# A change to a kernel

A Trainium2 kernel in raw Bass for eight cores. Each change is traced through the code before it is run; then its result is given, and at the end why.

## The inputs

From the reference program:

~~~python
D_MODEL = 1024
BATCH = 8
SEQ = 2048
DEPTH = 1
DEC_BATCH = 128
DEC_SEQ = 4
PLE_DIM = 256
D_SG = D_MODEL
SG_HEADS = 4
SG_HEAD_DIM = D_SG // SG_HEADS
CHUNK = 128
D_LRU = D_MODEL
LRU_BLOCKS = 8
LRU_BLOCK_DIM = D_LRU // LRU_BLOCKS
CONV_WIDTH = 4
LRU_C = 8.0
EPS = 1e-6
D_IN = 3 * D_SG + 2 * D_LRU
def setup_inputs(seed: int = 0) -> dict:
    key = jax.random.key(seed)
    ks = jax.random.split(key, 32)
    f32 = jnp.float32
    def nrm(k, shape, scale):
        return jax.random.normal(k, shape, f32) * scale
    a0 = jax.random.uniform(ks[20], (DEPTH, D_LRU), f32, 0.9, 0.999)
    s0 = a0 ** (1.0 / LRU_C)
    lru_lambda = jnp.log(s0) - jnp.log1p(-s0)
    return {
        'x_prompt': nrm(ks[0], (BATCH, SEQ, D_MODEL), 1.0),
        'x_sample': nrm(ks[1], (DEC_BATCH, DEC_SEQ, D_MODEL), 1.0),
        'p_prompt': nrm(ks[2], (DEPTH, BATCH, SEQ, PLE_DIM), 1.0),
        'p_sample': nrm(ks[3], (DEPTH, DEC_BATCH, DEC_SEQ, PLE_DIM), 1.0),
        'state_conv': nrm(ks[4], (DEPTH, DEC_BATCH, CONV_WIDTH - 1, D_LRU), 1.0),
        'state_lru': nrm(ks[5], (DEPTH, DEC_BATCH, D_LRU), 0.5),
        'norm_pre': 1.0 + nrm(ks[6], (DEPTH, D_MODEL), 0.05),
        'w_in': nrm(ks[7], (DEPTH, D_MODEL, D_IN), D_MODEL ** -0.5),
        'sg_norm': 1.0 + nrm(ks[8], (DEPTH, D_SG), 0.05),
        'sg_w': nrm(ks[9], (DEPTH, SG_HEADS, CHUNK, CHUNK), 0.5 * CHUNK ** -0.5),
        'sg_b': 1.0 + nrm(ks[10], (DEPTH, SG_HEADS, CHUNK), 0.05),
        'conv_w': nrm(ks[11], (DEPTH, CONV_WIDTH, D_LRU), CONV_WIDTH ** -0.5),
        'conv_b': nrm(ks[12], (DEPTH, D_LRU), 0.02),
        'lru_wa': nrm(ks[13], (DEPTH, LRU_BLOCKS, LRU_BLOCK_DIM, LRU_BLOCK_DIM), LRU_BLOCK_DIM ** -0.5),
        'lru_ba': nrm(ks[14], (DEPTH, D_LRU), 0.02),
        'lru_wx': nrm(ks[15], (DEPTH, LRU_BLOCKS, LRU_BLOCK_DIM, LRU_BLOCK_DIM), LRU_BLOCK_DIM ** -0.5),
        'lru_bx': nrm(ks[16], (DEPTH, D_LRU), 0.02),
        'lru_lambda': lru_lambda,
        'w_branch_sg': nrm(ks[17], (DEPTH, D_SG, D_MODEL), D_SG ** -0.5),
        'w_branch_lru': nrm(ks[18], (DEPTH, D_LRU, D_MODEL), D_LRU ** -0.5),
        'w_merge': nrm(ks[19], (DEPTH, D_MODEL, 2 * D_MODEL), D_MODEL ** -0.5),
        'b_merge': nrm(ks[21], (DEPTH, 2 * D_MODEL), 0.02),
        'w_out': nrm(ks[22], (DEPTH, D_MODEL, D_MODEL), D_MODEL ** -0.5),
        'norm_post': 1.0 + nrm(ks[23], (DEPTH, D_MODEL), 0.05),
        'w_ple': nrm(ks[24], (DEPTH, PLE_DIM, D_MODEL), PLE_DIM ** -0.5),
        'w_ple_gate': nrm(ks[25], (DEPTH, D_MODEL, D_MODEL), D_MODEL ** -0.5),
        'b_ple_gate': nrm(ks[26], (DEPTH, D_MODEL), 0.02),
    }
~~~

## The kernel

This version passes the check below. Parts that the changes do not touch are left out, as marked.

~~~python
import contextlib
import numpy as np
import concourse.bass as bass
import concourse.mybir as mybir
from concourse.bass_utils import run_bass_kernel_spmd
F32 = mybir.dt.float32
BF16 = mybir.dt.bfloat16
AF = mybir.ActivationFunctionType
ALU = mybir.AluOpType
NCORES = 8
D = 1024
KC = 8
TPR = 2048
NSQ = 16
TSM = 64
NTOK = TPR + TSM
PLE = 256
EPS = 1e-6
NT = 17
# ... lines 20 to 22 left out
LAG = 7
NX = 7
V0, B0, C0, O0 = 0, 8, 40, 72
def rows(t):
    return 128 if t < 16 else 64
# ... lines 28 to 30 left out
def v_step(j):
    out = []
    if 1 <= j <= NT:
        out.append((0, j - 1))
    if 1 + LAG <= j <= NT + LAG:
        out.append((1, j - 1 - LAG))
    return out
NSTEP = NT + LAG + 1
V_NO = {hv: n for n, hv in enumerate(x for j in range(NSTEP) for x in v_step(j))}
def bank_plan():
    banks, before, last = {}, {}, {}
    def take(key, bs):
        banks[key] = bs
        before[key] = [last[b] for b in bs if b in last]
        before[key] = list(dict.fromkeys(before[key]))
# ... lines 46 to 82 left out
def build_nc():
# ... lines 84 to 100 left out
    norm_pre = din("norm_pre", [1, D])
    sg_norm = din("sg_norm", [1, D])
    norm_post = din("norm_post", [1, D])
    yout = dout("yout", [NTOK, D])
# ... lines 105 to 107 left out
    chunkv_o = dout("chunkv", [TSM, D])
    with contextlib.ExitStack() as es:
        def sb(name, shape, dt):
            return es.enter_context(nc.sbuf_tensor(name, list(shape), dt))
        def sem(name):
            return es.enter_context(nc.semaphore(name))
        hT = sb("hT", [128, KC, NTOK], BF16)
        zy = sb("zy", [128, KC, NT * 128], BF16)
        ylru = sb("ylru", [128, KC, NTOK], BF16)
        mg = sb("mg", [128, KC, NTOK], BF16)
        ring = sb("ring", [128, NRING, KC, 128], BF16)
        S = sb("S", [128, 8192], F32)
# ... lines 120 to 124 left out
        ones_b = sb("ones_b", [128, 128], BF16)
# ... lines 126 to 132 left out
        WTs = sb("WTs", [64, 4, 64], BF16)
        bias2 = sb("bias2", [128, 1792], BF16)
        h0T = sb("h0T", [128, 8, 16], F32)
        fin_p = sb("fin_p", [128, KC, 4], F32)
        smalls = sb("smalls", [128, 64], F32)
# ... lines 138 to 144 stand in the diff
        d_r = [sem(f"d_r{i}") for i in range(NRING)]
        d_o = sem("d_o")
        d_wab = sem("d_wab")
        d_pT = sem("d_pT")
        d_wpl = sem("d_wpl")
        d_npost = sem("d_npost")
        d_wg = [sem(f"d_wg{i}") for i in range(2)]
        d_x1T = [sem(f"d_x1T{i}") for i in range(3)]
        d_out = sem("d_out")
        d_y = [sem(f"d_y{i}") for i in range(3)]
# ... lines 155 to 160 left out
        act_nrm = sem("act_nrm")
# ... lines 162 to 172 left out
        dve_msv = sem("dve_msv")
        pool_rsv = sem("pool_rsv")
# ... lines 175 to 228 left out
        pe_G = sem("pe_G")
        pe_P = sem("pe_P")
        act_sso = sem("act_sso")
        act_x1b = sem("act_x1b")
        act_tgt = sem("act_tgt")
        dve_mso = sem("dve_mso")
        pool_rso = sem("pool_rso")
        dve_x1s = sem("dve_x1s")
        dve_x1 = sem("dve_x1")
        dve_gp = sem("dve_gp")
        dve_y = sem("dve_y")
# ... lines 240 to 257 left out
        norms = S[0:1, 4096:6144]
# ... lines 259 to 284 left out
        pT = S[:, 4096:6208].bitcast(BF16).rearrange("p (j t) -> p j t", j=2)
        wpl = S[:, 6208:7232].bitcast(BF16).rearrange("p (j n) -> p j n", j=2)
        npost = smp[:, 0:1024]
        wg = halves(hT, 0, 8192).rearrange("p (s k n) -> p s k n", s=8, k=KC)
# ... lines 289 to 291 left out
        def x1T(t): return halves(zy, 22528 + (t % 3) * 2048, 1024).rearrange("p (k t) -> p k t", k=KC)
        def tgt(t): return words(ylru, (t % 2) * 4096, 1024)
        junk_o = halves(ylru, 20480, 1024)
        def yv(t): return words(ylru, 8192 + (t % 3) * 4096, 1024)
# ... lines 296 to 304 left out
        bghi = bias2[:, 768:1792]
        def q4(ap): return ap.rearrange("p (q t) -> p q t", t=4)
        def q5(ap): return ap.rearrange("p (q t) -> p q t", t=5)
        def c5(ap): return ap.rearrange("p (c q t) -> p c q t", c=8, t=5)
        def c4(ap): return ap.rearrange("p c (q t) -> p c q t", t=4)
        def pair(key):
            b = BANKS[key][0]
# ... lines 312 to 317 stand in the diff
        def so(t): return 48 + 3 * (t % 3)
        def wait_hT(te, t):
            te.wait_ge(dve_hT if t % 2 else act_hT, t // 2 + 1)
        def wait_empty(te, key):
            for old in BEFORE[key]:
                if old == "ris":
                    te.wait_ge(act_ris, 1)
                elif old[0] == "v":
                    te.wait_ge(dve_nv, V_NO[old[1:]] + 1)
                elif old[0] == "T":
# ... lines 328 to 332 left out
        def tensor_engine():
            te = nc.tensor
            mm = te.matmul
            def wait_chunk(i):
                te.wait_ge(d_r[i % NRING], 16 * (i // NRING + 1))
            def transposes(t):
                n = rows(t)
                b = BANKS[("T", t)][0]
                wait_empty(te, ("T", t))
                te.wait_ge(dve_xn, t + 1)
                for k in range(KC):
                    i = te.transpose(bankT(b)[:, k, 0:n], xn(t)[0:n, k * 128:(k + 1) * 128], ident[0:n, 0:n])
                i.then_inc(pe_T, 1)
            def v_half(half, t):
                n = rows(t)
                b = BANKS[("v", half, t)][0]
                if t == 0:
                    for s in range(4):
                        wait_chunk(4 * half + s)
                wait_empty(te, ("v", half, t))
                wait_hT(te, t)
                for k in range(KC):
                    i = mm(psA[0:n, b, :].rearrange("p (s t) -> p s t", s=4), lhsT=hT[:, k, t * 128:t * 128 + n],
                           rhs=ring[:, 4 * half:4 * half + 4, k, :], start=(k == 0), stop=(k == KC - 1))
                i.then_inc(pe_v, 1)
            def proj(key, i, src, done):
# ... lines 359 to 362 left out
                for h in range(2):
                    c0 = l0(u) + h * 512
                    for k in range(KC):
                        m = mm(psA[:, BANKS[key][h], :], lhsT=ring[:, i % NRING, k, :], rhs=src[:, k, c0:c0 + 512],
# ... lines 367 to 369 left out
            def proj_s(b, j, i, src):
                for k in range(KC):
                    m = mm(psA[:, b, j * 64:(j + 1) * 64], lhsT=ring[:, i % NRING, k, :], rhs=src[:, k, TPR:NTOK],
                           start=(k == 0), stop=(k == KC - 1))
                return m
            def spatial(u):
                c, head = u // 2, u // 4
                wait_empty(te, ("s", u))
                for h in range(2):
                    b = BANKS[("s", u)][h]
                    mm(psA[:, b, :].rearrange("p (j t) -> p j t", j=4), lhsT=ones_b[:],
                       rhs=bhi[:, head:head + 1, :].broadcast_to([128, 4, 128]), start=True, stop=False, skip_group_check=True)
                    for j in range(4):
                        t = (l0(u) + h * 512) // 128 + j
                        i = mm(psA[:, b, j * 128:(j + 1) * 128], lhsT=zy[:, c, t * 128:(t + 1) * 128], rhs=WT[:, head, :],
                               start=False, stop=True, skip_group_check=True)
                i.then_inc(pe_s, 1)
            def gates_ri(u):
                c = u // 2
                te.wait_ge(dve_xcb, u + 1)
                for key, w, done in ((("r", u), 0, pe_r), (("i", u), 1, pe_i)):
                    wait_empty(te, key)
                    for h in range(2):
                        i = mm(psA[:, BANKS[key][h], :], lhsT=wab[:, w, c, :], rhs=xcb(u)[:, h * 512:(h + 1) * 512], start=True, stop=True)
                    i.then_inc(done, 1)
            def samples(c):
# ... lines 396 to 398 left out
                for j, kind in enumerate(("xl", "gl", "u", "g")):
                    proj_s(b, j, chunk(kind, c), hT)
                mm(psA[:, b, 256:320], lhsT=ones_b[:], rhs=bshi[:, head, :], start=True, stop=False)
                mm(psA[:, b, 256:320], lhsT=zy[0:64, c, 2048:2176], rhs=WTs[:, head, :], start=False, stop=True).then_inc(pe_sm, 1)
            def warm_up(n):
                for i in range(n):
                    mm(psA[:, 1, :].rearrange("p (j t) -> p j t", j=4), lhsT=ident[:], rhs=ident[:, None, :].broadcast_to([128, 4, 128]),
# ... lines 406 to 431 stand in the diff
            for c in range(KC):
                a, b = 2 * c, 2 * c + 1
                proj(("xl", a), chunk("xl", c), hT, pe_xl)
                proj(("xl", b), chunk("xl", c), hT, pe_xl)
                proj(("u", a), chunk("u", c), hT, None)
                if c == 0:
                    te.wait_ge(dve_nv, 2 * NT)
# ... lines 439 to 462 left out
            for c in range(KC):
# ... lines 464 to 474 left out
                if c == 0:
                    wait_empty(te, "ris")
                    te.wait_ge(dve_xcbs, 1)
                    for w in range(2):
                        for cc in range(KC):
                            i = mm(psA[:, BANKS["ris"][w], cc * 64:(cc + 1) * 64], lhsT=wab[:, w, cc, :], rhs=xcb_s[:, cc * 64:(cc + 1) * 64],
# ... lines 481 to 490 left out
            def out_proj(t):
                n = rows(t)
                if t < 2:
                    wait_empty(te, ("O", t))
                else:
                    te.wait_ge(dve_x1s, t - 1)
# ... lines 497 to 503 left out
                for hf in range(2):
                    for k in range(KC):
                        i = mm(psA[0:n, pair_o(t) + hf, :].rearrange("p (s t) -> p s t", s=4), lhsT=mg[:, k, t * 128:t * 128 + n],
                               rhs=ring[:, o0 + 4 * hf:o0 + 4 * hf + 4, k, :], start=(k == 0), stop=(k == KC - 1))
                i.then_inc(pe_o, 1)
            def gate(t):
# ... lines 510 to 527 stand in the diff
                for hf in range(2):
                    if t == 0 and hf == 0:
# ... lines 530 to 539 stand in the diff
            out_proj(2)
            ple(0)
            out_proj(3)
            for t in range(NT - 1):
                gate(t)
                if t:
                    ple(t)
                if t + 4 < NT:
                    out_proj(t + 4)
            ple(NT - 1)
            gate(NT - 1)
# ... lines 551 to 558 stand in the diff
                n = rows(t)
                act(out=junk_x(t)[0:n, :], in_=xt(t)[0:n, :], func=AF.Square,
                    accum_out=smalls[0:n, sx(t):sx(t) + 1])._wait_ge(d_x[t % NX], 16 * (t // NX + 1)).then_inc(act_ssx, 1)
            def copy_hT(t):
                n = rows(t)
                b = BANKS[("T", t)][0]
                act(out=hT[:, :, t * 128:t * 128 + n], in_=bankT(b)[:, :, 0:n], func=AF.Copy)._wait_ge(pe_T, t + 1).then_inc(act_hT, 1)
            def square_v(half, t):
                n = rows(t)
                no = V_NO[(half, t)]
                b = BANKS[("v", half, t)][0]
                se.wait_ge(pe_v, no + 1)
                for hh in range(2):
                    act(out=junk_v(no)[0:n, hh * 256:(hh + 1) * 256], in_=psA[0:n, b, hh * 256:(hh + 1) * 256], func=AF.Square,
                        accum_out=smalls[0:n, sv(no) + hh:sv(no) + hh + 1]).then_inc(act_ssv, 1)
            def setup():
                se.wait_ge(d_pv, 16)
                act(out=cct[:, 0:8], in_=pv[:, 56:64], func=AF.Exp, scale=-1.0).then_inc(act_cct, 1)
                act(out=cct[:, 8:16], in_=cct[:, 0:8], func=AF.Ln, bias=1.0)._wait_ge(act_cct, 1).then_inc(act_cct, 1)
            act(out=junk_x(3)[:, 0:2], in_=nhalf[:], func=AF.Square)._wait_ge(dve_const, 1)
            square_x(0)
            act(out=npre, in_=psA[:, 2:4, :].rearrange("p a b -> p (a b)"), func=AF.Copy)._wait_ge(pe_nrm, 1).then_inc(act_nrm, 1)
            act(out=nsg, in_=psA[:, 4:6, :].rearrange("p a b -> p (a b)"), func=AF.Copy)._wait_ge(pe_nrm, 2).then_inc(act_nrm, 1)
            square_x(1)
# ... lines 583 to 596 stand in the diff
                c = u // 2
                if u >= 2:
                    se.wait_ge(dve_ysg, u - 1)
                act(out=xlb(u)[:, 3:1027], in_=pair(("xl", u)), func=AF.Copy)._wait_ge(pe_xl, u + 1)
                i = act(out=xc(u), in_=pair(("xl", u)), func=AF.Identity, scale=CW(3, c), bias=CB(c))
# ... lines 602 to 604 left out
            def copy_s(u):
                if u % 2 == 0:
                    se.wait_ge(dve_halo, u // 2 + 1)
                se.wait_ge(dve_conv, 3 * u + 3)
                act(out=xlb(u)[:, 3:1027], in_=pair(("s", u)), func=AF.Copy)._wait_ge(pe_s, u + 1).then_inc(act_s, 1)
            def exp_a(u):
                c = u // 2
                act(out=ab(u), in_=ab(u), func=AF.Exp, scale=SA(c), bias=SA(c))._wait_ge(act_r, u + 1).then_inc(act_a, 1)
            def square_a(u):
                if u >= 2:
                    se.wait_ge(dve_ylru, u - 1)
                act(out=wb(u), in_=ab(u), func=AF.Square)._wait_ge(act_a, u + 1).then_inc(act_sq, 1)
            def mult(u):
                act(out=wb(u), in_=wb(u), func=AF.Sqrt, scale=-0.25, bias=0.25)._wait_ge(act_sq, u + 1).then_inc(act_mult, 1)
            def silu_gl(u):
                if u >= 3:
                    se.wait_ge(dve_ylru, u - 2)
                act(out=p_(u), in_=pair(("gl", u)), func=AF.Silu)._wait_ge(pe_gl, u + 1).then_inc(act_gl, 1)
            def tanh_ri(u):
                c = u // 2
                if u >= 3:
                    se.wait_ge(dve_scan, u - 2)
                act(out=ab(u), in_=pair(("r", u)), func=AF.Tanh, scale=0.5, bias=HBA(c))._wait_ge(pe_r, u + 1).then_inc(act_r, 1)
                act(out=bt(u), in_=pair(("i", u)), func=AF.Tanh, scale=0.5, bias=HBX(c))._wait_ge(pe_i, u + 1).then_inc(act_i, 1)
            def silu_g(u):
                if u:
                    se.wait_ge(dve_ysg, u)
                act(out=sgv, in_=pair(("g", u)), func=AF.Silu)._wait_ge(pe_g, u + 1).then_inc(act_g, 1)
            def samples(c):
                b = BANKS[("sm", c)][0]
                ps = psA[:, b, 0:320].rearrange("p (j t) -> p j t", j=5)
                if c:
                    se.wait_ge(dve_ysgs, c)
# ... lines 638 to 640 left out
            se.wait_ge(dve_set, 7)
# ... lines 642 to 669 left out
            def tanh_m(v):
                c = v // 2
                if v >= 2:
                    se.wait_ge(dve_mg, v - 1)
                elif v == 1:
                    se.wait_ge(dve_scan, NU - 1)
                act(out=ta(v), in_=pair(("ma", v)), func=AF.Tanh, scale=0.5, bias=HBMA(c))._wait_ge(pe_ma, v + 1).then_inc(act_ma, 1)
                act(out=tb(v), in_=pair(("mb", v)), func=AF.Tanh, scale=0.5, bias=HBMB(c))._wait_ge(pe_mb, v + 1).then_inc(act_mb, 1)
            def sample_gates(c):
                b = BANKS[("smg", c)][0]
                if c == 0:
                    se.wait_ge(dve_ylru, NU)
                if c >= 2:
                    se.wait_ge(dve_mgs, c - 1)
                act(out=tsg[:, c % 2, 0, :], in_=psA[:, b, 0:64], func=AF.Tanh, scale=0.5, bias=HBMA(c))._wait_ge(pe_smg, c + 1)
                act(out=tsg[:, c % 2, 1, :], in_=psA[:, b, 64:128], func=AF.Tanh, scale=0.5, bias=HBMB(c)).then_inc(act_smg, 1)
            def sample_recurrence():
                b = BANKS["ris"][0]
                se.wait_ge(pe_ris, 1)
                se.wait_ge(dve_a5, 1)
                for c in range(KC):
                    act(out=tr_s[:, c, :], in_=psA[:, b, c * 64:(c + 1) * 64], func=AF.Tanh, scale=0.5, bias=HBA(c))
                    i = act(out=ti_s[:, c, :], in_=psA[:, b + 1, c * 64:(c + 1) * 64], func=AF.Tanh, scale=0.5, bias=HBX(c))
                i.then_inc(act_ris, 1)
                se.wait_ge(act_ris, 1)
                for c in range(KC):
                    i = act(out=c5(a5)[:, c, :, 1:5], in_=q4(tr_s[:, c, :]), func=AF.Exp, scale=SA(c), bias=SA(c))
                i.then_inc(act_ws, 1)
                act(out=q4(w_s), in_=q5(a5)[:, :, 1:5], func=AF.Square)._wait_ge(act_ws, 1).then_inc(act_ws, 1)
                act(out=w_s, in_=w_s, func=AF.Sqrt, scale=-0.25, bias=0.25)._wait_ge(act_ws, 2).then_inc(act_ws, 1)
# ... lines 700 to 705 left out
            def square_o(t):
                n = rows(t)
                se.wait_ge(pe_o, t + 1)
                if t:
                    se.wait_ge(act_sso, t)
                o2 = psA[0:n, pair_o(t):pair_o(t) + 2, :].rearrange("p a b -> p (a b)")
                act(out=junk_o[0:n, :], in_=o2, func=AF.Square, accum_out=smalls[0:n, so(t):so(t) + 1]).then_inc(act_sso, 1)
            def cast_x1(t):
                n = rows(t)
                if t >= 3:
                    se.wait_ge(d_x1T[t % 3], 16 * (t // 3))
                act(out=x1b(t)[0:n, :], in_=x1(t)[0:n, :], func=AF.Copy)._wait_ge(dve_x1, t + 1).then_inc(act_x1b, 1)
            def tanh_g(t):
# ... lines 719 to 725 stand in the diff
            cast_x1(0)
            cast_x1(1)
            for t in range(NT - 1):
                if t + 2 < NT:
                    square_o(t + 2)
# ... lines 731 to 739 stand in the diff
            tsc = ve.tensor_scalar
            tt = ve.tensor_tensor
            copy = ve.tensor_copy
            ve.memset(nhalf[:], -0.5)
            ve.memset(one_f[:], 1.0)
            ve.memset(ones_b[:], 1.0).then_inc(dve_const, 1)
            ve.memset(bias2[:], 0.0).then_inc(dve_zero, 1)
            def ms_x(t):
                n = rows(t)
                c0 = sx(t)
                tsc(out=smalls[0:n, c0 + 1:c0 + 2], in0=smalls[0:n, c0:c0 + 1], scalar1=1.0 / D, scalar2=EPS, op0=ALU.mult,
                    op1=ALU.add)._wait_ge(act_ssx, t + 1).then_inc(dve_msx, 1)
            def norm_x(t):
                n = rows(t)
                if t == 0:
                    ve.wait_ge(act_nrm, 1)
                if t >= 3:
                    ve.wait_ge(pe_T, t - 2)
                stt(out=xn(t)[0:n, :], in0=xt(t)[0:n, :], scalar=smalls[0:n, sx(t) + 2:sx(t) + 3], in1=npre[0:n, :], op0=ALU.mult,
                    op1=ALU.mult)._wait_ge(pool_rsx, t + 1).then_inc(dve_xn, 1)
            def copy_hT(t):
                n = rows(t)
                b = BANKS[("T", t)][0]
                copy(out=hT[:, :, t * 128:t * 128 + n], in_=bankT(b)[:, :, 0:n])._wait_ge(pe_T, t + 1).then_inc(dve_hT, 1)
            def ms_v(half, t):
                n = rows(t)
                no = V_NO[(half, t)]
                c0 = sv(no)
                tsc(out=smalls[0:n, c0 + 2:c0 + 4], in0=smalls[0:n, c0:c0 + 2], scalar1=1.0 / 256, scalar2=EPS, op0=ALU.mult,
                    op1=ALU.add)._wait_ge(act_ssv, 2 * no + 2).then_inc(dve_msv, 1)
            def norm_v(half, t):
                n = rows(t)
                no = V_NO[(half, t)]
                b = BANKS[("v", half, t)][0]
                if no == 0:
                    ve.wait_ge(act_nrm, 2)
                ve.wait_ge(pool_rsv, no + 1)
                for hh in range(2):
                    ch = half * 4 + hh * 2
                    if t < 16:
                        dst = zy[0:n, ch:ch + 2, t * 128:(t + 1) * 128]
                    else:
                        dst = zf[0:n, ch * 128:(ch + 2) * 128].rearrange("p (c t) -> p c t", c=2)
                    i = stt(out=dst, in0=psA[0:n, b, hh * 256:(hh + 1) * 256].rearrange("p (c t) -> p c t", c=2),
                            scalar=smalls[0:n, sv(no) + 4 + hh:sv(no) + 5 + hh],
                            in1=nsg[0:n, ch * 128:(ch + 2) * 128].rearrange("p (c t) -> p c t", c=2), op0=ALU.mult, op1=ALU.mult)
                i.then_inc(dve_nv, 1)
                if t == 16:
                    copy(out=zy[0:n, half * 4:half * 4 + 4, 2048:2176],
                         in_=zf[0:n, half * 512:(half + 1) * 512].rearrange("p (c t) -> p c t", c=4))._wait_ge(dve_nv, no + 1).then_inc(dve_zs, 1)
            def setup_rows():
                ve.wait_ge(d_rows, 16)
                ve.wait_ge(pool_mask, 3)
                ve.wait_ge(dve_zero, 1)
                copy(out=bias2[0:2, :], in_=rows_f[0:2, :]).then_inc(dve_set, 1)
                copy(out=rows_t[0:2, :], in_=bias2[0:2, :])._wait_ge(dve_set, 1).then_inc(dve_set, 1)
                stt(out=bias2[0:2, :], in0=rows_t[0:2, :], scalar=negm[:, 0:1], in1=rows_f[0:2, :], op0=ALU.mult, op1=ALU.add)._wait_ge(dve_set, 2).then_inc(dve_set, 1)
                ve.memset(xlb(0)[:, 0:3], 0.0)._wait_ge(dve_set, 3).then_inc(dve_set, 1)
            def setup():
                ve.wait_ge(d_small, 16 * 4)
                ve.wait_ge(pool_mask, 5)
                copy(out=WT[:], in_=sgw_f).then_inc(dve_set, 1)
                copy(out=WTs[:], in_=sgws_f[0:64]).then_inc(dve_set, 1)
                copy(out=xls7[:, :, :, 0:3], in_=sconvT.rearrange("p (c q j) -> p c q j", c=8, j=3))
                ve.wait_ge(act_cct, 2)
# ... lines 805 to 829 stand in the diff
                c = u // 2
                for j in range(3):
                    if u % 2 and j == 1:
                        times_u(u - 1)
                    i = stt(out=xc(u), in0=xlb(u)[:, j:j + 1024], scalar=CW(j, c), in1=xc(u), op0=ALU.mult, op1=ALU.add)
# ... lines 835 to 839 left out
                if u >= 2:
                    ve.wait_ge(pe_i, u - 1)
                copy(out=xcb(u), in_=xc(u))._wait_ge(dve_conv, 3 * u + 3).then_inc(dve_xcb, 1)
            def halo(u):
# ... lines 844 to 846 left out
                ve.wait_ge(dve_halo, c + 1)
            def times_u(u):
                tt(out=xlb(u)[:, 3:1027], in0=xlb(u)[:, 3:1027], in1=pair(("u", u)), op=ALU.mult)._wait_ge(act_s, u + 1).then_inc(dve_us, 1)
            def recur(u):
                c = u // 2
                ve.wait_ge(act_mult, u + 1)
                tt(out=bt(u), in0=wb(u), in1=bt(u), op=ALU.mult)._wait_ge(dve_ix, u + 1).then_inc(dve_bt, 1)
                init = 0.0 if u % 2 == 0 else wb(u - 1)[:, 1023:1024]
                ve.tensor_tensor_scan(out=wb(u), data0=ab(u), data1=bt(u), initial=init, op0=ALU.mult,
                                      op1=ALU.add)._wait_ge(dve_bt, u + 1).then_inc(dve_scan, 1)
                if u == 4:
                    ve.wait_ge(d_out, 16)
                tt(out=ylru[:, c, l0(u):l0(u) + 1024], in0=wb(u), in1=p_(u), op=ALU.mult)._wait_ge(dve_scan, u + 1).then_inc(dve_ylru, 1)
                if u % 2:
                    copy(out=fin_p[:, c, 3:4], in_=wb(u)[:, 1023:1024]).then_inc(dve_fin, 1)
            def gate_x(u):
                stt(out=bt(u), in0=bt(u), scalar=1.0, in1=xc(u), op0=ALU.add, op1=ALU.mult)._wait_ge(act_i, u + 1).then_inc(dve_ix, 1)
            def gated(u):
                c = u // 2
                ve.wait_ge(dve_us, u + 1)
                tt(out=zy[:, c, l0(u):l0(u) + 1024], in0=xlb(u)[:, 3:1027], in1=sgv, op=ALU.mult)._wait_ge(act_g, u + 1).then_inc(dve_ysg, 1)
            def samples(c):
                b = BANKS[("sm", c)][0]
                ps = psA[:, b, 0:320].rearrange("p (j t) -> p j t", j=5)
                tt(out=us_s[:], in0=sg_s[:], in1=ps[:, 2, :], op=ALU.mult)._wait_ge(act_sm, c + 1).then_inc(dve_sms, 1)
                tt(out=zy[:, c, TPR:NTOK], in0=us_s[:], in1=ps[:, 4, :], op=ALU.mult)._wait_ge(dve_sms, c + 1).then_inc(dve_ysgs, 1)
# ... lines 873 to 888 left out
            ve.memset(a5, 0.0).then_inc(dve_a5, 1)
            for c in range(KC):
                tsc(out=q4(xc_s[:, c, :]), in0=xls7[:, c, :, 3:7], scalar1=CW(3, c), scalar2=CB(c), op0=ALU.mult, op1=ALU.add).then_inc(dve_convs, 1)
            for j in range(3):
                ve.wait_ge(dve_convs, 8 * (j + 1))
                for c in range(KC):
                    stt(out=q4(xc_s[:, c, :]), in0=xls7[:, c, :, j:j + 4], scalar=CW(j, c), in1=q4(xc_s[:, c, :]), op0=ALU.mult,
                        op1=ALU.add).then_inc(dve_convs, 1)
# ... lines 897 to 899 left out
            def branch_a(v):
                ve.wait_ge(act_ma, v + 1)
                stt(out=ta(v), in0=ta(v), scalar=1.0, in1=pair(("bA", v)), op0=ALU.add, op1=ALU.mult)._wait_ge(pe_bA, v + 1).then_inc(dve_t1, 1)
            def branch_b(v):
                c = v // 2
                if v == 4:
                    ve.wait_ge(d_out, 64)
                stt(out=tb(v), in0=tb(v), scalar=1.0, in1=pair(("bB", v)), op0=ALU.add, op1=ALU.mult)._wait_ge(pe_bB, v + 1).then_inc(dve_t2, 1)
                tt(out=mg[:, c, l0(v):l0(v) + 1024], in0=ta(v), in1=tb(v), op=ALU.add)._wait_ge(dve_t2, v + 1).then_inc(dve_mg, 1)
            def sample_recurrence():
                ve.wait_ge(act_ris, 1)
                flat = xc_s.rearrange("p c t -> p (c t)")
                ti = ti_s.rearrange("p c t -> p (c t)")
                stt(out=ti, in0=ti, scalar=1.0, in1=flat, op0=ALU.add, op1=ALU.mult).then_inc(dve_rs, 1)
                copy(out=q5(bt5)[:, :, 0], in_=h0T[:].rearrange("p c q -> p (c q)"))
                ve.wait_ge(act_ws, 3)
                tt(out=q5(bt5)[:, :, 1:5], in0=q4(w_s), in1=q4(ti), op=ALU.mult)._wait_ge(dve_rs, 1).then_inc(dve_rs, 1)
                ve.tensor_tensor_scan(out=h5, data0=a5, data1=bt5, initial=0.0, op0=ALU.mult, op1=ALU.add)._wait_ge(dve_rs, 2).then_inc(dve_rs, 1)
                tt(out=c4(ylru[:, :, TPR:NTOK]), in0=c5(h5)[:, :, :, 1:5], in1=c4(p_s), op=ALU.mult)._wait_ge(dve_rs, 3).then_inc(dve_ylrus, 1)
            def sample_merge(c):
                b = BANKS[("smb", c)][0]
                t2 = tsg[:, c % 2]
                ve.wait_ge(act_smg, c + 1)
                stt(out=t2, in0=t2, scalar=1.0, in1=psA[:, b, 0:128].rearrange("p (j t) -> p j t", j=2), op0=ALU.add,
                    op1=ALU.mult)._wait_ge(pe_smb, c + 1).then_inc(dve_smb, 1)
                tt(out=mg[:, c, TPR:NTOK], in0=tsg[:, c % 2, 0, :], in1=tsg[:, c % 2, 1, :], op=ALU.add)._wait_ge(dve_smb, c + 1).then_inc(dve_mgs, 1)
# ... lines 926 to 937 left out
            def ms_o(t):
                n = rows(t)
                c0 = so(t)
                tsc(out=smalls[0:n, c0 + 1:c0 + 2], in0=smalls[0:n, c0:c0 + 1], scalar1=1.0 / D, scalar2=4.0 * EPS, op0=ALU.mult,
                    op1=ALU.add)._wait_ge(act_sso, t + 1).then_inc(dve_mso, 1)
            def out_norm(t):
                n = rows(t)
                if t == 0:
                    ve.wait_ge(d_npost, 16)
                o2 = psA[0:n, pair_o(t):pair_o(t) + 2, :].rearrange("p a b -> p (a b)")
                stt(out=x1(t)[0:n, :], in0=o2, scalar=smalls[0:n, so(t) + 2:so(t) + 3], in1=npost[0:n, :], op0=ALU.mult,
# ... lines 949 to 965 stand in the diff
            out_norm(1)
            for t in range(NT):
                if t + 2 < NT:
                    ms_o(t + 2)
                if t:
                    out_gate(t - 1, 1)
                if t + 2 < NT:
# ... lines 973 to 978 stand in the diff
                o = i - NRING
                if o >= 0:
                    if o < B0:
                        ge.wait_ge(pe_v, V_NO[(o // 4, NT - 1)] + 1)
                    elif o < C0:
# ... lines 984 to 995 left out
            def rstd(done, no, before, c_in, c_out, w, n):
                ge.wait_ge(before, no)
                ge.tensor_tensor(out=smalls[0:n, c_out:c_out + w], in0=smalls[0:n, c_in:c_in + w], in1=nhalf[0:n, 0:w], op=ALU.pow).then_inc(done, 1)
# ... lines 999 to 1015 left out
            for i in range(4):
                refill(i)
            ge.wait_ge(dve_const, 1)
            ge.affine_select(out=ones_b[:], in_=ones_b[:], compare_op=ALU.is_ge, fill=0.0, base=1, pattern=[[0, 128]],
# ... lines 1020 to 1040 stand in the diff
                    ge.dma_start(out=wab[:].rearrange("p a b c -> p (a b c)"), in_=wab_in).then_inc(d_wab, 16)
                if 11 <= j < 15:
                    refill(j - 3)
            for i in range(12, C0 + 12):
                refill(i)
            ge.wait_ge(dve_ylru, NU)
            ge.dma_start(out=pT.rearrange("p j t -> p (j t)"), in_=pin).then_inc(d_pT, 16)
            ge.dma_start(out=wpl.rearrange("p j n -> p (j n)"), in_=wpl_in).then_inc(d_wpl, 16)
# ... lines 1049 to 1051 left out
            for hf in range(2):
                ge.dma_start(out=wg[:, 4 * hf:4 * hf + 4].rearrange("p s k n -> p (s k n)"),
                             in_=wpg[:, hf * 4096:(hf + 1) * 4096]).then_inc(d_wg[hf], 16)
            for t in range(NT):
                rstd(pool_rso, t + 1, dve_mso, so(t) + 1, so(t) + 2, 1, rows(t))
        def sync_engine():
            sp = nc.sync
            def load_x(t):
                if t >= NX:
                    sp.wait_ge(dve_xn, t - NX + 1)
                sp.dma_start(out=xt(t)[0:rows(t), :], in_=xin[t * 128:t * 128 + rows(t), :]).then_inc(d_x[t % NX], 16)
            load_x(0)
            sp.wait_ge(d_x[0], 16)
            load_x(1)
            for t in range(2, 5):
                sp.wait_ge(d_r[t - 1], 16)
                load_x(t)
            for t in range(5, NT):
                load_x(t)
                if t == 10:
                    sp.dma_start(out=sgw_f, in_=sgw.rearrange("p (h t) -> p h t", h=4)).then_inc(d_small, 16)
                    sp.dma_start(out=sgws_f[0:64], in_=sgws.rearrange("p (h t) -> p h t", h=4)).then_inc(d_small, 16)
                    sp.dma_start(out=sconvT, in_=sconv).then_inc(d_small, 16)
                    sp.dma_start(out=h0T[:].rearrange("p c q -> p (c q)"), in_=slru).then_inc(d_small, 16)
            sp.wait_ge(dve_nv, 2 * NT)
            sp.dma_start(out=chunkv_o, in_=zf[0:64, :]).then_inc(d_out, 16)
            sp.wait_ge(dve_fin, 16)
            sp.dma_start(out=finp_o, in_=fin_p[:].rearrange("p c j -> p (c j)")).then_inc(d_out, 16)
            sp.wait_ge(dve_ylrus, 1)
            sp.dma_start(out=xls_o, in_=xls7.rearrange("p c q j -> p (c q j)")).then_inc(d_out, 16)
            sp.dma_start(out=hs_o, in_=h5).then_inc(d_out, 16)
            sp.wait_ge(d_out, 64)
            sp.dma_start(out=npost, in_=norm_post.broadcast_to([128, D])).then_inc(d_npost, 16)
            def load_xo(t):
                if t >= 4:
                    sp.wait_ge(dve_x1, t - 3)
                sp.dma_start(out=xo(t)[0:rows(t), :], in_=xin[t * 128:t * 128 + rows(t), :]).then_inc(d_xo[t % 4], 16)
            def transpose_x1(t):
                n = rows(t)
                sp.wait_ge(act_x1b, t + 1)
                if t >= 3:
                    sp.wait_ge(pe_G, t - 2)
                sp.dma_start(out=x1T(t)[:, :, 0:n], in_=x1b(t)[0:n, :], transpose=True).then_inc(d_x1T[t % 3], 16)
            sp.wait_ge(pe_smg, KC)
            for t in range(4):
                load_xo(t)
            transpose_x1(0)
            transpose_x1(1)
            for t in range(NT):
                if t + 4 < NT:
# ... lines 1102 to 1111 stand in the diff
        gpsimd_engine()
        sync_engine()
    return nc
def kernel(x_prompt, x_sample, p_prompt, p_sample, state_conv, state_lru,
           norm_pre, w_in, sg_norm, sg_w, sg_b, conv_w, conv_b,
# ... lines 1117 to 1136 left out
    shared = {
# ... lines 1138 to 1145 left out
        "norm_pre": f(norm_pre).reshape(1, D), "sg_norm": f(sg_norm).reshape(1, D), "norm_post": f(norm_post).reshape(1, D),
    }
    in_maps = []
    for i in range(NCORES):
        sq = slice(NSQ * i, NSQ * (i + 1))
        m = dict(shared)
        m["xin"] = np.concatenate([x_prompt[i], x_sample[sq].reshape(TSM, D)], axis=0)
        p = np.concatenate([p_prompt[0, i], p_sample[0, sq].reshape(TSM, PLE)], axis=0)
# ... lines 1154 to 1172 left out
~~~

## The check

Each version is built for the chip and then run in the instruction-level simulator with its race detector on. The run must end, and the outputs must be finite and agree with the reference within bounds. A version can fail by a data race, a semaphore race, a deadlock, NaN or inf, wrong values, a read of memory that it has not written, or a refusal by the build. The simulator fills memory that was never written with NaN and refuses most reads of bytes that still belong to an earlier tile.

## Change 1, to the kernel above

~~~diff
--- before.py
+++ after.py
@@ -138,7 +138,8 @@
         psA = es.enter_context(nc.psum_tensor("psA", [128, 8, 512], F32))
         d_pv = sem("d_pv")
         d_rows = sem("d_rows")
-        d_nrm = sem("d_nrm")
+        d_npre = sem("d_npre")
+        d_nsg = sem("d_nsg")
         d_small = sem("d_small")
         d_x = [sem(f"d_x{i}") for i in range(NX)]
         d_xo = [sem(f"d_xo{i}") for i in range(4)]
@@ -312,6 +313,8 @@
             return psA[:, b:b + 2, :].rearrange("p a b -> p (a b)")
         def bankT(b): return psA[:, b, :].bitcast(BF16).rearrange("p (k t) -> p k t", k=KC)
         def pair_o(t): return 2 * ((t + 1) % 2)
+        def bank_g(t): return 0 if t == 15 else 4
+        def bank_p(t): return 2 if t == 16 else 6
         def l0(u): return (u % 2) * 1024
         def sx(t): return 3 * (t % 4)
         def sv(n): return 12 + 6 * (n % 6)
@@ -406,26 +409,24 @@
                        start=True, stop=True)
             def broadcast_norms():
                 te.wait_ge(dve_const, 1)
-                te.wait_ge(d_nrm, 32)
                 for q in range(4):
+                    if q % 2 == 0:
+                        te.wait_ge(d_nsg if q else d_npre, 16)
                     i = mm(psA[:, 2 + q, :], lhsT=one_f[:], rhs=norms[:, q * 512:(q + 1) * 512], start=True, stop=True)
                     if q % 2:
                         i.then_inc(pe_nrm, 1)
             te.wait_ge(pool_id, 1)
-            warm_up(3)
             broadcast_norms()
-            for j in range(NSTEP):
-                for half, t in v_step(j):
-                    if half == 0:
-                        v_half(half, t)
+            transposes(0)
+            warm_up(10)
+            te.wait_ge(act_nrm, 2)
+            v_half(0, 0)
+            transposes(1)
+            for j in range(2, NSTEP):
                 if j < NT:
                     transposes(j)
-                if j == 0:
-                    warm_up(16)
-                    te.wait_ge(act_nrm, 2)
                 for half, t in v_step(j):
-                    if half == 1:
-                        v_half(half, t)
+                    v_half(half, t)
             te.wait_ge(dve_set, 7)
             te.wait_ge(pool_ones, 1)
             te.wait_ge(d_wab, 16)
@@ -510,18 +511,22 @@
                 n = rows(t)
                 if t == 0:
                     wait_empty(te, ("G", 0))
+                elif t < 15:
+                    te.wait_ge(act_tgt, t)
+                elif t == 15:
+                    te.wait_ge(dve_x1s, 16)
                 else:
-                    te.wait_ge(act_tgt, t)
+                    te.wait_ge(act_tgt, 16)
                 te.wait_ge(d_x1T[t % 3], 16 * (t // 3 + 1))
-                for hf in range(2):
+                for b, c0, w in ((4, 0, 512), (5, 512, 256), (0, 768, 256)) if t == NT - 1 else ((bank_g(t), 0, 512), (bank_g(t) + 1, 512, 512)):
                     if t == 0:
-                        te.wait_ge(d_wg[hf], 16)
-                    cs = slice(hf * 512, (hf + 1) * 512)
-                    mm(psA[0:n, 4 + hf, :], lhsT=ones_b[:, 0:n], rhs=bghi[:, cs], start=True, stop=False, skip_group_check=True)
+                        te.wait_ge(d_wg[c0 // 512], 16)
+                    s0 = c0 // 128
+                    mm(psA[0:n, b, 0:w], lhsT=ones_b[:, 0:n], rhs=bghi[:, c0:c0 + w], start=True, stop=False, skip_group_check=True)
                     for k in range(KC):
-                        i = mm(psA[0:n, 4 + hf, :].rearrange("p (s t) -> p s t", s=4), lhsT=x1T(t)[:, k, 0:n], rhs=wg[:, 4 * hf:4 * hf + 4, k, :],
+                        i = mm(psA[0:n, b, 0:w].rearrange("p (s t) -> p s t", t=128), lhsT=x1T(t)[:, k, 0:n], rhs=wg[:, s0:s0 + w // 128, k, :],
                                start=False, stop=(k == KC - 1), skip_group_check=True)
-                    if hf or t == NT - 1:
+                    if c0 or t == NT - 1:
                         i.then_inc(pe_G, 1)
             def ple(t):
                 n = rows(t)
@@ -530,10 +535,12 @@
                         wait_empty(te, ("P", 0))
                         te.wait_ge(d_pT, 16)
                         te.wait_ge(d_wpl, 16)
+                    elif t == NT - 1:
+                        te.wait_ge(dve_x1s, NT)
                     elif t:
                         te.wait_ge(dve_gp, 2 * t - 1 + hf)
                     for j in range(2):
-                        i = mm(psA[0:n, 6 + hf, :], lhsT=pT[:, j, t * 128:t * 128 + n], rhs=wpl[:, j, hf * 512:(hf + 1) * 512], start=(j == 0), stop=(j == 1))
+                        i = mm(psA[0:n, bank_p(t) + hf, :], lhsT=pT[:, j, t * 128:t * 128 + n], rhs=wpl[:, j, hf * 512:(hf + 1) * 512], start=(j == 0), stop=(j == 1))
                     i.then_inc(pe_P, 1)
             out_proj(0)
             out_proj(1)
@@ -551,8 +558,8 @@
         def scalar_engine():
             se = nc.scalar
             act = se.activation
-            se.dma_start(out=norms[:, 0:1024], in_=norm_pre).then_inc(d_nrm, 16)
-            se.dma_start(out=norms[:, 1024:2048], in_=sg_norm).then_inc(d_nrm, 16)
+            se.dma_start(out=norms[:, 0:1024], in_=norm_pre).then_inc(d_npre, 16)
+            se.dma_start(out=norms[:, 1024:2048], in_=sg_norm).then_inc(d_nsg, 16)
             se.dma_start(out=rows_f[0:2, :], in_=rows2).then_inc(d_rows, 16)
             se.dma_start(out=pv[:], in_=vecs).then_inc(d_pv, 16)
             def square_x(t):
@@ -583,14 +590,10 @@
             for j in range(NSTEP):
                 if j < NT and j % 2 == 0:
                     copy_hT(j)
-                for half, t in v_step(j):
-                    if half == 0:
-                        square_v(half, t)
                 if j + 2 < NT:
                     square_x(j + 2)
                 for half, t in v_step(j):
-                    if half == 1:
-                        square_v(half, t)
+                    square_v(half, t)
                 if j == 9:
                     setup()
             def evac_xl(u):
@@ -719,7 +722,7 @@
                 n = rows(t)
                 if t >= 2:
                     se.wait_ge(dve_y, 2 * (t - 1))
-                g2 = psA[0:n, 4:6, :].rearrange("p a b -> p (a b)")
+                g2 = psA[0:n, bank_g(t):bank_g(t) + 2, :].rearrange("p a b -> p (a b)")
                 act(out=tgt(t)[0:n, :], in_=g2, func=AF.Tanh, scale=0.5)._wait_ge(pe_G, t + 1).then_inc(act_tgt, 1)
             square_o(0)
             square_o(1)
@@ -731,9 +734,8 @@
                 tanh_g(t)
                 if t + 2 < NT:
                     cast_x1(t + 2)
-            for hf in range(2):
-                cs = slice(hf * 512, (hf + 1) * 512)
-                act(out=tgt(16)[0:64, cs], in_=psA[0:64, 4 + hf, :], func=AF.Tanh, scale=0.5)._wait_ge(pe_G, NT + hf).then_inc(act_tgt, 1)
+            for n, (b, c0, w) in enumerate(((4, 0, 512), (5, 512, 256), (0, 768, 256))):
+                act(out=tgt(16)[0:64, c0:c0 + w], in_=psA[0:64, b, 0:w], func=AF.Tanh, scale=0.5)._wait_ge(pe_G, NT + n).then_inc(act_tgt, 1)
         def vector_engine():
             ve = nc.vector
             stt = ve.scalar_tensor_tensor
@@ -805,25 +807,25 @@
                 tsc(out=cct[:, 16:24], in0=cct[:, 8:16], scalar1=-4.0, scalar2=None, op0=ALU.mult)
                 tsc(out=hb[:, 0:16], in0=pv[:, 40:56], scalar1=0.5, scalar2=None, op0=ALU.mult)
                 tsc(out=hb[:, 16:32], in0=pv[:, 64:80], scalar1=0.5, scalar2=None, op0=ALU.mult).then_inc(dve_set, 1)
-            setup_rows()
+            def of_step(j, half, do):
+                for h, t in v_step(j):
+                    if h == half:
+                        do(h, t)
             ms_x(0)
             norm_x(0)
+            setup_rows()
             ms_x(1)
-            for j in range(NSTEP + 1):
+            for j in range(NSTEP + 2):
+                if j < NT and j % 2:
+                    copy_hT(j)
+                of_step(j - 1, 1, ms_v)
                 if j + 1 < NT:
                     norm_x(j + 1)
-                if j < NT and j % 2:
-                    copy_hT(j)
-                for half, t in v_step(j):
-                    if half == 0:
-                        ms_v(half, t)
                 if j + 2 < NT:
                     ms_x(j + 2)
-                for half, t in v_step(j):
-                    if half == 1:
-                        ms_v(half, t)
-                for half, t in v_step(j - 1):
-                    norm_v(half, t)
+                of_step(j - 1, 0, norm_v)
+                of_step(j, 0, ms_v)
+                of_step(j - 1, 1, norm_v)
                 if j == 11:
                     setup()
             def conv(u):
@@ -949,17 +951,19 @@
                     op1=ALU.mult)._wait_ge(pool_rso, t + 1).then_inc(dve_x1s, 1)
                 ve.wait_ge(d_xo[t % 4], 16 * (t // 4 + 1))
                 tt(out=x1(t)[0:n, :], in0=x1(t)[0:n, :], in1=xo(t)[0:n, :], op=ALU.add)._wait_ge(dve_x1s, t + 1).then_inc(dve_x1, 1)
-            def out_gate(t, hf):
-                n = rows(t)
-                cs = slice(hf * 512, (hf + 1) * 512)
-                if hf == 0 or t == NT - 1:
-                    ve.wait_ge(act_tgt, t + hf + 1 if t == NT - 1 else t + 1)
-                stt(out=tgt(t)[0:n, cs], in0=tgt(t)[0:n, cs], scalar=1.0, in1=psA[0:n, 6 + hf, :], op0=ALU.add,
-                    op1=ALU.mult)._wait_ge(pe_P, 2 * t + hf + 1).then_inc(dve_gp, 1)
-                if t >= 3 and hf == 0:
+            def out_gate(t, part):
+                n = rows(t)
+                c0, w = ((0, 512), (512, 256), (768, 256))[part] if t == NT - 1 else (part * 512, 512)
+                cs = slice(c0, c0 + w)
+                hf = c0 // 512
+                if part == 0 or t == NT - 1:
+                    ve.wait_ge(act_tgt, t + part + 1 if t == NT - 1 else t + 1)
+                stt(out=tgt(t)[0:n, cs], in0=tgt(t)[0:n, cs], scalar=1.0, in1=psA[0:n, bank_p(t) + hf, c0 - hf * 512:c0 - hf * 512 + w],
+                    op0=ALU.add, op1=ALU.mult)._wait_ge(pe_P, 2 * t + hf + 1).then_inc(dve_gp, 1)
+                if t >= 3 and part == 0:
                     ve.wait_ge(d_y[t % 3], 16 * (t // 3))
                 stt(out=yv(t)[0:n, cs], in0=tgt(t)[0:n, cs], scalar=0.5, in1=x1(t)[0:n, cs], op0=ALU.mult,
-                    op1=ALU.add)._wait_ge(dve_gp, 2 * t + hf + 1).then_inc(dve_y, 1)
+                    op1=ALU.add)._wait_ge(dve_gp, 2 * t + part + 1).then_inc(dve_y, 1)
             ms_o(0)
             out_norm(0)
             ms_o(1)
@@ -973,6 +977,7 @@
                     out_norm(t + 2)
                 out_gate(t, 0)
             out_gate(NT - 1, 1)
+            out_gate(NT - 1, 2)
         def gpsimd_engine():
             ge = nc.gpsimd
             def refill(i):
@@ -1020,21 +1025,19 @@
                              channel_multiplier=-1).then_inc(pool_ones, 1)
             rstd(pool_rsx, 1, dve_msx, sx(0) + 1, sx(0) + 2, 1, rows(0))
             rstd(pool_rsx, 2, dve_msx, sx(1) + 1, sx(1) + 2, 1, rows(1))
-            for j in range(NSTEP):
+            def rstd_v(j, half):
+                for h, t in v_step(j):
+                    if h == half:
+                        no = V_NO[(h, t)]
+                        rstd(pool_rsv, no + 1, dve_msv, sv(no) + 2, sv(no) + 4, 2, rows(t))
+            for j in range(NSTEP + 1):
                 if j < 4:
                     refill(4 + j)
-                for half, t in v_step(j):
-                    if half == 0:
-                        no = V_NO[(half, t)]
-                        rstd(pool_rsv, no + 1, dve_msv, sv(no) + 2, sv(no) + 4, 2, rows(t))
+                rstd_v(j - 1, 1)
                 if j + 2 < NT:
                     t = j + 2
                     rstd(pool_rsx, t + 1, dve_msx, sx(t) + 1, sx(t) + 2, 1, rows(t))
-                for half, t in v_step(j):
-                    if half == 0:
-                        continue
-                    no = V_NO[(half, t)]
-                    rstd(pool_rsv, no + 1, dve_msv, sv(no) + 2, sv(no) + 4, 2, rows(t))
+                rstd_v(j, 0)
                 if j == 9:
                     masks()
                 if j == 10:
@@ -1102,10 +1105,14 @@
                     load_xo(t + 4)
                 if t + 2 < NT:
                     transpose_x1(t + 2)
-                sp.wait_ge(dve_y, 2 * t + 2)
-                sp.dma_start(out=yout[t * 128:t * 128 + rows(t), :], in_=yv(t)[0:rows(t), :]).then_inc(d_y[t % 3], 16)
+                if t < NT - 1:
+                    sp.wait_ge(dve_y, 2 * t + 2)
+                    sp.dma_start(out=yout[t * 128:t * 128 + rows(t), :], in_=yv(t)[0:rows(t), :]).then_inc(d_y[t % 3], 16)
+            for n, (c0, w) in enumerate(((0, 512), (512, 256), (768, 256))):
+                sp.wait_ge(dve_y, 2 * NT - 1 + n)
+                sp.dma_start(out=yout[TPR:NTOK, c0:c0 + w], in_=yv(NT - 1)[0:TSM, c0:c0 + w]).then_inc(d_y[(NT - 1) % 3], 16)
             for s in range(3):
-                sp.wait_ge(d_y[s], 16 * len(range(s, NT, 3)))
+                sp.wait_ge(d_y[s], 16 * (len(range(s, NT, 3)) + (2 if s == (NT - 1) % 3 else 0)))
         tensor_engine()
         scalar_engine()
         vector_engine()
~~~

### Trace

**Step 1. Hunks in diff order.**
- Semaphores: `d_nrm` splits into `d_npre` and `d_nsg`.
- Bank helpers: `bank_g` is 0 for tile 15, else 4. `bank_p` is 2 for tile 16, else 6.
- PE head: the norms are broadcast first, `warm_up(10)` follows `transposes(0)`, and each later step issues the transpose, then both v halves.
- `gate`: new waits, and three column pieces for tile 16 (banks 4, 5, 0).
- `ple`: tile 16 waits on `dve_x1s` instead of `dve_gp` and writes banks 2, 3.
- ACT: split DMA semaphores, `square_x` before both `square_v`, `tanh_g` on `bank_g`, three final tanh pieces.
- DVE: `setup_rows` moves after `norm_x(0)`, the loop is reordered with one more trip, and `out_gate` takes parts.
- Pool: half-1 rstd is delayed by one step.
- SP: the last output goes out as three DMAs.

**Step 2. Norm semaphores.** Are both DMAs waited for? `q=0` waits `d_npre` 16 and `q=2` waits `d_nsg` 16. Each semaphore has one DMA, so 16 means all data landed. `npre` is read from banks 2-3 after `pe_nrm` 1, while PE writes banks 4-5. `v_half(0, 0)` still follows `te.wait_ge(act_nrm, 2)`. As before, `transposes(0)` precedes that wait. The bank plan lines are left out.

**Step 3. Order of counters in the v phase.** NSTEP = 25. Half 0 runs in steps 1..17 and half 1 in steps 8..24. Does any counter leave V_NO order? On DVE trip j, `ms_v` handles step j-1 half 1, then step j half 0, which is number order. `norm_v` handles step j-1 half 0, then half 1, also in order. Trip 25 normalises step 24 and trip 26 does nothing. Pool runs `rstd_v(j - 1, 1)`, then `rstd_v(j, 0)`; its trip 25 covers step 24. All counts match.

**Step 4. Deadlock in the v phase.**
- PE's T(j) needs `norm_x(j)`, on DVE trip j-1.
- Before it that trip needs `copy_hT(j-1)`, from T(j-1), and `ms_v` of step j-2 half 1, whose matmul PE issued before T(j-1).
- The matching rstd is on Pool trip j-2, after `rstd_v(j - 3, 1)`; DVE trip j-2 supplies that one's input.
- `square_x(j)` is on ACT trip j-2, behind work of step j-3 and possibly `copy_hT(j-2)`.

Every edge goes back in time. On the first trips `norm_x(0)` needs `act_nrm` 1 and `pool_rsx` 1, neither behind `setup_rows`. `setup_rows` formerly stood before `ms_x(0)`, so its `pool_mask` wait cannot depend on a Pool instruction behind that rstd. No cycle appears in the printed lines.

**Step 5. Slots in `smalls`.** `square_x(t)` reuses the slot of t-4. For t=5, ACT trip 3 comes after `copy_hT(2)`, hence after T(2), `norm_x(2)` and `ms_x(1)`. For t=4, `copy_hT(2)` orders it after `ms_x(0)`. The v slots repeat every six numbers, behind the bank wait on `dve_nv`. The addresses of `xn`, `rows_t` and the junk buffers are left out.

**Step 6. PSUM banks in the tail.** `pair_o(15)` is 0 and `pair_o(16)` is 2. `gate(15)` writes banks 0-1 after `dve_x1s` 16, so `out_norm(15)` has read them, after `square_o(15)` through `act_sso`. `ple(16)` writes banks 2-3 after `dve_x1s` 17, which is `out_norm(16)`. `gate(16)` waits `act_tgt` 16, so `tanh_g(14)` has left 4-5 and `tanh_g(15)` has left 0-1. Each piece of `gate(16)` starts its own bank, so no `first_mm` clears another open group.

**Step 7. Shapes and counts in the tail.** The pieces use `s0` = 0, 4, 6 with 4, 2, 2 blocks of 128. `pe_G` reaches 16, then 17, 18, 19, as the tanh pieces expect. `out_gate(16, part)` waits `act_tgt` 17..19, `pe_P` 33, 34, 34 and `dve_gp` 33..35. SP waits `dve_y` 33, 34, 35. `d_y[1]` ends at 16·(6+2) = 128, the awaited total.

**Step 8. What else did the removed wait order?** `ple(16)` formerly waited `dve_gp` 31 and 32. `tgt(t)` has two slots, so `tgt(16)` lies on `tgt(14)`. `tanh_g` guards reuse with `se.wait_ge(dve_y, 2 * (t - 1))`, which for tile 16 would be 30. The final pieces bypass `tanh_g` and wait only on `pe_G`. ACT's last direct wait, in `tanh_g(15)`, is `dve_y` 28, which covers `out_gate` through tile 13.

DVE order near the end:
- trip 14: `out_gate(13, 1)`, `out_norm(16)`, `out_gate(14, 0)`
- trip 15: `out_gate(14, 1)`, `out_gate(15, 0)`

So `dve_x1s` 17 arrives before any work on `tgt(14)`.

**Step 9. Does another path restore the order?** On PE, `ple(15)` precedes `gate(16)` and waits `dve_gp` 29 and 30. Count 30 is the first `stt` of `out_gate(14, 1)`. The second is `stt(out=yv(t)[0:n, cs], in0=tgt(t)[0:n, cs], ...)`; it itself waits for count 30, reads `tgt(14)` columns 512-1023 and increments only `dve_y` to 30. Columns 0-511 are covered, since their read precedes that first `stt` on the FIFO queue.

For columns 512-1023:
- `gate(16)` also waits `d_x1T[1]` 96. SP issues that transpose on trip 14 before its wait for `dve_y` 30; its previous wait was 28.
- `act_x1b` 17 leads back to `out_norm(16)`, before `out_gate(14, 0)`.
- `act_tgt` 16 leads back to `tanh_g(15)`, with `dve_y` 28 and `gate(15)`.
- `dve_gp` 31 and 32 now have no waiter on PE or ACT.

Nothing makes the ACT writes of `tgt(16)[0:64, 512:768]` and `[0:64, 768:1024]` follow that DVE read. The Trainium skill's overview says engines run in parallel and synchronise only through semaphores, so this is an unordered write after read. In time many matmuls separate the two, so values would probably survive.

**Step 10. Remaining place.** `yv(16)` reuses the slot of tile 13, and part 0 waits `d_y[1]` 80, the five earlier DMAs there. That closes.

**Step 11. Weighing.** The head reordering and the new banks close on printed waits. The fault left is the lost order on the shared `tgt` slot: DVE's second read of `tgt(14)` against ACT's tanh pieces 1 and 2 of tile 16. It exists on every schedule as a missing semaphore path, so a data race is forecast. The doubt is whether the detector reports a pair so far apart in time.

Verdict before the run: it fails with a data race (chance of passing: 14 in 100).

### Result

The version failed with a data race.

~~~text
RaceCondition: Single-core race (core 0)
WRITE(ylru) without proper synchronization with prior op READ(ylru) which is DVE instruction #574, but this WRITE is only synchronized with DVE instructions through #573.
Prior Instruction I-5826 : DVE TensorScalarPtr wait:S[dve_gp]>=30 out=[dt.float32@ylru_set+4608:[[8448, 128], [1, 512]]] in=[dt.float32@ylru_set+512:[[8448, 128], [1, 512]], 0.5, dt.float32@zy_set+2560:[[8704, 128], [1, 512]]] op0=AluOpType.mult reverse0=False op1=AluOpType.add reverse1=False apply_transpose=False is_tensor_scalar_addr=False is_scalar_tensor_tensor=True is_tensor_tensor_scan=False negate_second_output=False  update:S[dve_y]++1
Current Instruction I-5065 : ACT Activation wait:S[pe_G]>=18 out=[dt.float32@ylru_set+512:[[8448, 64], [1, 256]]] in=[dt.float32@psA_set+2560:[[4096, 64], [1, 256]], 0, 0.5, 0] func=ActivationFunctionType.Tanh  update:S[act_tgt]++1
~~~

## Trying a fix

Step 9 found this: DVE #574 is the `yv(14)` read of `tgt(14)` columns 512-1023, waiting `dve_gp` 30; I-5065 is tanh piece 1, `pe_G` 18, at `ylru_set+512`. ACT must wait for `dve_y` 30, the bound `tanh_g` would use, before rewriting that slot.

~~~diff
--- before.py
+++ after.py
@@ -735,4 +735,5 @@
                 if t + 2 < NT:
                     cast_x1(t + 2)
+            se.wait_ge(dve_y, 2 * (NT - 2))
             for n, (b, c0, w) in enumerate(((4, 0, 512), (5, 512, 256), (0, 768, 256))):
                 act(out=tgt(16)[0:64, c0:c0 + w], in_=psA[0:64, b, 0:w], func=AF.Tanh, scale=0.5)._wait_ge(pe_G, NT + n).then_inc(act_tgt, 1)
~~~

Count 30 is the second increment of `out_gate(14, 1)`, so all three ACT writes follow the last read of `tgt(14)`. That DVE work needs `act_tgt` 15, `pe_P` 30 and `d_y[2]` 64, none of them behind the new wait, so no cycle forms. Later `dve_y` increments are ordered behind the counted ones. The other tail slots and banks closed in the trace; a second race in left-out lines remains the small risk. Chance of passing: 91 in 100.

The patched version passed the check.

The pass confirms that no other fault shows in the check; the patched version was not run on a chip. The patch cures the race, for the unreported third piece too. It gives up one small overlap: the first piece now also waits for `dve_y` 30, though `dve_gp` 30 already covered its columns. Putting the wait after the first piece would keep that overlap. The change's banks, pieces and reordered head all stay.

## Why change 1 failed

The deciding rule is the message's: a write must be ordered after every earlier read of the same bytes. The Trainium skill's overview agrees that engines synchronise only through semaphores. In the passing kernel `ple(16)` waited for `dve_gp` 31 and 32, raised by `out_gate(15, ...)` behind that read on the in-order DVE queue. On a chip many matmuls lie between the two accesses, so harm is possible but not settled (not run).

The trace in hindsight. The forecast was right, and steps 8 and 9 decided it; both hold. Step 1 is inexact in one place that nothing later rests on: PE issues `v_half(0, 0)` before `transposes(1)`, and only the steps from 2 on put the transpose first. The result settles the doubt in step 11 about whether the detector reports so distant a pair. Steps 2, 4 and 5 lean on the left-out bank plan or left-out lines such as `masks()`; the pass of the patched version is consistent with them. "values would probably survive" in step 9 is a guess, not run.

To carry over. When a wait is removed or replaced, here because its matmul has moved to other PSUM banks, list what the old wait also ordered downstream, here ACT's reuse of a two-slot SBUF buffer. A count raised by the first of two readers does not cover the second.
